# Reordering the seven-product q/k/v projection: z gates moved beside attention, operand sets built just before the products, per-tile head norms

A Trainium2 kernel in Tile, reviewed for correctness before it was run.

## The reference

~~~python
import jax, jax.numpy as jnp
from jax import lax
import numpy as np
D_MODEL = 1024
BATCH = 1
SEQ = 2048
DEPTH = 2
CHUNK = 64
PLE_DIM = 256
N_A = DEPTH // 2
N_B = DEPTH - N_A
POOL_WINDOWS = (2, 4, 8, 16)
N_POOL_GROUPS = len(POOL_WINDOWS)
POOL_GROUP_DIM = D_MODEL // N_POOL_GROUPS
POOL_WMAX = max(POOL_WINDOWS)
SB_HEADS = 16
SB_HEAD_DIM = D_MODEL // SB_HEADS
SB_SCALE = SB_HEAD_DIM ** -0.5
Q_BLOCK = 128
EPS = 1e-6
kernel_name = "yoco_pool_stickbreaking_hybrid"
def rms_norm(x, g):
    xf = x.astype(jnp.float32)
    y = xf * lax.rsqrt(jnp.mean(xf * xf, axis=-1, keepdims=True) + EPS)
    return (y * g.astype(jnp.float32)).astype(x.dtype)
def pool_mixer(h, w_in, w_group, scale, w_out):
    B, S, _ = h.shape
    u, z = jnp.split(h @ w_in, 2, axis=-1)
    u = u.reshape(B, S, N_POOL_GROUPS, POOL_GROUP_DIM)
    uf = u.astype(jnp.float32)
    cs = jnp.cumsum(uf, axis=1)
    cs_ext = jnp.pad(cs, ((0, 0), (POOL_WMAX, 0), (0, 0), (0, 0)))
    pos1 = jnp.arange(1, S + 1)
    means = []
    for g, w in enumerate(POOL_WINDOWS):
        lo = cs_ext[:, POOL_WMAX - w: POOL_WMAX - w + S, g]
        cnt = jnp.minimum(pos1, w).astype(jnp.float32)[None, :, None]
        means.append((cs[:, :, g] - lo) / cnt)
    pooled = (jnp.stack(means, axis=2) - uf).astype(h.dtype)
    mixed = jnp.einsum('bsgc,gcd->bsgd', pooled, w_group).reshape(B, S, D_MODEL) * scale
    return (mixed * jax.nn.silu(z)) @ w_out
def split_heads(t):
    B, S, _ = t.shape
    return t.reshape(B, S, SB_HEADS, SB_HEAD_DIM).transpose(0, 2, 1, 3)
def stick_breaking_attention(q, k, v):
    S = q.shape[2]
    outs = []
    for blk in range(S // Q_BLOCK):
        t0 = blk * Q_BLOCK
        L = t0 + Q_BLOCK
        logits = jnp.einsum('bhtd,bhsd->bhts', q[:, :, t0:L], k[:, :, :L]).astype(jnp.float32) * SB_SCALE
        t_idx = t0 + jnp.arange(Q_BLOCK)[:, None]
        s_idx = jnp.arange(L)[None, :]
        mask = s_idx < t_idx
        log_keep = jnp.where(mask, jax.nn.log_sigmoid(-logits), 0.0)
        later = lax.cumsum(log_keep, axis=log_keep.ndim - 1, reverse=True) - log_keep
        log_a = jax.nn.log_sigmoid(logits) + later
        a = jnp.where(mask, jnp.exp(log_a), 0.0)
        outs.append(jnp.einsum('bhts,bhsd->bhtd', a.astype(v.dtype), v[:, :, :L]))
    return jnp.concatenate(outs, axis=2)
def setup_inputs(seed: int = 0) -> dict:
    key = jax.random.key(seed)
    ks = jax.random.split(key, 20)
    D, C = D_MODEL, POOL_GROUP_DIM
    f32 = jnp.float32
    def nrm(k, shape, fan_in, gain=1.0):
        return jax.random.normal(k, shape, f32) * (gain * fan_in ** -0.5)
    def gain(k, shape):
        return 1.0 + 0.05 * jax.random.normal(k, shape, f32)
    return {
        "x": jax.random.normal(ks[0], (BATCH, SEQ, D), f32),
        "p": jax.random.normal(ks[1], (DEPTH, BATCH, SEQ, PLE_DIM), f32),
        "a_norm": gain(ks[2], (N_A, D)),
        "a_w_in": nrm(ks[3], (N_A, D, 2 * D), D),
        "a_w_group": nrm(ks[4], (N_A, N_POOL_GROUPS, C, C), C),
        "a_scale": gain(ks[5], (N_A, D)),
        "a_w_out": nrm(ks[6], (N_A, D, D), D, 0.5),
        "kv_norm": gain(ks[7], (D,)),
        "w_kv": nrm(ks[8], (D, 2 * D), D),
        "k_norm": gain(ks[9], (SB_HEAD_DIM,)),
        "b_norm": gain(ks[10], (N_B, D)),
        "b_w_in": nrm(ks[11], (N_B, D, 2 * D), D),
        "b_q_norm": gain(ks[12], (N_B, SB_HEAD_DIM)),
        "b_w_out": nrm(ks[13], (N_B, D, D), D, 0.5),
        "ple_w": nrm(ks[14], (DEPTH, PLE_DIM, D), PLE_DIM, 0.5),
        "ple_gate_w": nrm(ks[15], (DEPTH, D, D), D),
    }
def reference(x, p, a_norm, a_w_in, a_w_group, a_scale, a_w_out, kv_norm, w_kv, k_norm,
              b_norm, b_w_in, b_q_norm, b_w_out, ple_w, ple_gate_w):
    B, S, _ = x.shape
    k_sh = v_sh = None
    for i in range(DEPTH):
        if i < N_A:
            h = rms_norm(x, a_norm[i])
            x = x + pool_mixer(h, a_w_in[i], a_w_group[i], a_scale[i], a_w_out[i])
        else:
            j = i - N_A
            if j == 0:
                kv_in = rms_norm(x, kv_norm)
                k_all, v_all = jnp.split(kv_in @ w_kv, 2, axis=-1)
                k_sh = rms_norm(split_heads(k_all), k_norm)
                v_sh = split_heads(v_all)
            h = rms_norm(x, b_norm[j])
            q, z = jnp.split(h @ b_w_in[j], 2, axis=-1)
            q = rms_norm(split_heads(q), b_q_norm[j])
            o = stick_breaking_attention(q, k_sh, v_sh)
            o = o.transpose(0, 2, 1, 3).reshape(B, S, D_MODEL)
            x = x + (o * jax.nn.silu(z)) @ b_w_out[j]
        x = x + (p[i] @ ple_w[i]) * jax.nn.sigmoid(x @ ple_gate_w[i])
    return x
_drawn_inputs = setup_inputs
def setup_inputs(seed=0):
    import zlib
    import numpy as np
    out = dict(_drawn_inputs(seed))
    spreads = {}
    factors = {'a_norm': 3.169,
     'a_scale': 4.426,
     'kv_norm': 6.002,
     'k_norm': 8.0,
     'b_norm': 5.954,
     'b_q_norm': 8.0}
    for name, (base, spread) in spreads.items():
        noise = np.random.default_rng([zlib.crc32(name.encode()), seed]).standard_normal(out[name].shape)
        drawn = base * np.exp(spread * noise) if base else spread * noise
        out[name] = __import__('jax').numpy.asarray(drawn.astype(out[name].dtype))
    for name, factor in factors.items():
        out[name] = (out[name] * factor).astype(out[name].dtype)
    return out
~~~

## The kernel before

This version passed the check below.

Parts that the change does not touch are left out, as marked.

~~~python
import heapq
from collections import deque
from contextlib import ExitStack
import concourse.bass as bass
import concourse.tile as tile
from concourse import mybir
from concourse._compat import with_exitstack
from concourse.masks import make_identity
F32 = mybir.dt.float32
F32R = mybir.dt.float32r
AF = mybir.ActivationFunctionType
ALU = mybir.AluOpType
AX = mybir.AxisListType
P = 128
D = 1024
S = 2048
KT = D // P
NH = 16
HD = 64
W5 = 512
WB = 256
NSUB = S // W5
EPS = 1e-6
WIN = (2, 4, 8, 16)
HALO = 16
UNITS = 9
LAG_T, LAG_G = 3, 4
# ... lines 28 to 32 left out
def trunk_kernel(ctx, tc, x, p, a_norm, wu_t, wz_a, w_group, a_scale, a_w_out, kv_norm, w_kv,
                 k_norm, b_norm, b_w_q, b_w_z, b_q_norm, b_w_out, ple_a, ple_b, gate_a, gate_b, out):
    nc = tc.nc
    V, A, G = nc.vector, nc.scalar, nc.gpsimd
# ... lines 37 to 48 left out
    def after(n, do):
        heapq.heappush(waiting, (time["now"] + n, time["seq"], do))
        time["seq"] += 1
    def store(n, **k):
        after(n, lambda: nc.sync.dma_start(**k))
# ... lines 54 to 58 left out
    def pass_time(n=1):
        time["now"] += n
        while waiting and waiting[0][0] <= time["now"]:
            heapq.heappop(waiting)[2]()
    lag = []
    def timed(gen):
        for _ in gen:
            pass_time()
            n = state["until"]
            calm = state["solo"] or min(7, n // 2) <= state["since"] <= n - 3
            if lag and calm and time["now"] >= max(state["next"], lag[0][0]):
                lag.pop(0)[1]()
                state["next"] = time["now"] + 9
            yield
    def alone(gen):
        for _ in timed(gen):
            pass
    cp = ctx.enter_context(tc.tile_pool(name="cp", bufs=1))
    dram = ctx.enter_context(tc.tile_pool(name="dram", bufs=1, space=bass.MemoryType.DRAM))
    ident = cp.tile([P, P], F32, name="ident")
    make_identity(nc, ident)
    ones = cp.tile([P, 1], F32, name="ones")
    V.memset(ones, 1.0)
    floor = cp.tile([P, W5], F32, name="floor")
    V.memset(floor, 0.0)
    G.affine_select(out=floor[:, W5 - P :], in_=floor[:, W5 - P :], pattern=[[-1, P]], compare_op=ALU.is_gt,
                    fill=1.0, base=0, channel_multiplier=1)
    neghalf = cp.tile([P, 32], F32, name="neghalf")
    V.memset(neghalf, -0.5)
    rcnt = cp.tile([P, 4, HALO], F32, name="rcnt")
    for g, w in enumerate(WIN):
        V.memset(rcnt[:, g, :], 1.0 / w)
        for i in range(w - 1):
            V.memset(rcnt[:, g, i : i + 1], 1.0 / (i + 1))
    g_a = cp.tile([P, KT], F32, name="g_a")
    gains = cp.tile([P, 3 * KT], F32, name="gains")
    g_s, g_b, g_kv = (gains[:, i * KT : (i + 1) * KT] for i in range(3))
    gqk = cp.tile([P, 1], F32, name="gqk")
    gs = cp.tile([P, 2], F32, name="gs")
    halo = [[cp.tile([P, HALO], F32, name=f"halo{o}_{i}") for i in range(2)] for o in range(KT)]
    for o in range(KT):
        V.memset(halo[o][0], 0.0)
    def scratch(name, shape):
        return dram.tile(shape, F32, name=name)
    x2d = [[scratch(f"x2d{s}_{o}", [P, W5]) for o in range(KT)] for s in range(NSUB)]
    zd = [[scratch(f"zd{s}_{o}", [P, W5]) for o in range(KT)] for s in range(NSUB)]
    od = [[scratch(f"od{s}_{o}", [P, 2, W5]) for o in range(KT)] for s in range(NSUB)]
    qd = [[scratch(f"qd{s}_{h}", [2, HD, W5]) for h in range(NH)] for s in range(NSUB)]
    kd = [[scratch(f"kd{s}_{h}", [2, HD, W5]) for h in range(NH)] for s in range(NSUB)]
    vd = [[scratch(f"vd{s}_{b}", [8, P, 4, P]) for b in range(2)] for s in range(NSUB)]
    vraw = [scratch(f"vraw{b}", [S, W5]) for b in range(2)]
    pool = ctx.enter_context(tc.tile_pool(name="pool", bufs=2))
    psum = ctx.enter_context(tc.tile_pool(name="psum", bufs=2, space=bass.MemoryType.PSUM))
    def flat(tag, bufs, dt=F32):
        return lambda nm, dt=dt: pool.tile([P, W5], dt, tag=tag, name=nm, bufs=bufs)
    io_ = flat("io", 4)
    ring = deque([None] * 4, maxlen=4)
    def io(nm, owner=None):
        if ring[0] is not None:
            settle(ring[0])
        ring.append(owner)
        return io_(nm)
    tmp_ = lambda nm: pool.tile([P, HALO + W5], F32, tag="tmp", name=nm, bufs=6)
    tmp = lambda nm: tmp_(nm)[:, 0:W5]
    row = flat("row", 11)
    keyt = flat("kk", 2, F32R)
    valt = flat("vv", 2, F32R)
    qryt = flat("q", 4, F32R)
    ppt = flat("pp", 8)
    pair = lambda nm: pool.tile([P, 2, W5], F32R, tag="act", name=nm, bufs=17)
    t4 = lambda nm: pool.tile([P, 2, W5], F32R, tag="t4", name=nm, bufs=4)
    att = lambda nm: pool.tile([P, 2, W5], F32R, tag="at", name=nm, bufs=3)
    def bank(tag, nm):
        return psum.tile([P, W5], F32, tag=tag, name=nm, bufs={"psd": 3, "pso": 1}.get(tag, 2))
# ... lines 133 to 139 left out
    def rsqrt_mean(out_ap, ss, n, tag):
        w = ss.shape[-1]
        ms = pool.tile([P, w], F32, tag=tag + "ms", name="ms")
        G.tensor_scalar(out=ms, in0=ss, scalar1=1.0 / n, scalar2=EPS, op0=ALU.mult, op1=ALU.add)
        G.tensor_tensor(out=out_ap, in0=ms, in1=neghalf[:, 0:w], op=ALU.pow)
    def booted(ins):
        if state["boot"]:
            tc.keep_in_program_order(ins)
    def split(pr, src, lo, n=0):
        high = lambda: A.copy(out=half_of(pr, 0), in_=src)
        low = lambda: lo.tensor_tensor(out=half_of(pr, 1), in0=src, in1=f(half_of(pr, 0)), op=ALU.subtract)
# ... lines 151 to 160 left out
    held_split = tc.keep_in_program_order
    def put_split(pr, raw, kts, gain):
        if gain is None:
            held_split(A.copy(out=pr[:, 0], in_=raw))
# ... lines 165 to 172 left out
    def unit(key, src, kts, n, gain, keep):
        kk = len(kts)
        pr = pool.tile([P, 2, kk, n], F32R, tag="wpair", name="wpair", bufs=UNITS)
        if key in once:
            nc.sync.dma_start(out=f(pr), in_=once[key])
            return pr, kts
        raw = io("wraw", pr).rearrange("q (k n) -> q k n", k=kk)
        booted(nc.sync.dma_start(out=raw, in_=src[:, kts[0] : kts[-1] + 1]))
        def finish():
            put_split(pr, raw, kts, gain)
            if keep:
                store(70, out=once[key], in_=f(pr))
        if keep:
            once[key] = scratch(f"once{len(once)}", [P, 2, kk, n])
        if state["boot"]:
            later.append(finish)
        elif gain is not None:
            finish()
        else:
# ... lines 192 to 195 left out
    def settle(pr):
        finish = unsplit.pop(id(pr), None)
        if finish:
            finish()
    def pump():
        while wq["out"] < len(plan) and wq["out"] - wq["back"] < wq["cap"]:
            key, src, kts, n, gain, keep = plan[wq["out"]]
            if src is None and (key not in once or wq["out"] < first_chunk):
                return
            held.append(unit(key, src, kts, n, gain, keep))
            wq["out"] += 1
    def take(n):
        pump()
        return [held.popleft() for _ in range(n)]
    def give_back():
        wq["back"] += 1
        pump()
    PAIRS = [(0, 1), (2, 3), (4, 5), (6, 7)]
    KINDS = "vkq"
    PRODUCTS = ("p1", "p2", "p6", "p3", "p5", "p7", "p4")
    WHOLE = {"p1": (0, 0), "p2": (0, 4), "p3": (1, 4)}
    mixed = {(kind, name): scratch(f"mixed{kind}{name}", [P, 4, W5]) for kind in KINDS for name in PRODUCTS
             if name not in WHOLE}
    def plan_block(nm, src, b, gain=None, keep=False, order=PAIRS):
        for kts in order:
            plan.append(((nm, b, kts), None if src is None else src[b], kts, WB, gain, keep))
    def plan_kinds():
        for kind in KINDS:
            src, gain = {"q": (b_w_q, g_b), "k": (w_kv, g_kv), "v": (w_kv, g_kv)}[kind]
            b0 = 2 if kind == "v" else 0
            for name in PRODUCTS:
                for i in range(4):
                    if name in WHOLE:
                        b, k0 = WHOLE[name]
                        plan.append(((kind, name, i), src[b0 + b], (k0 + i,), W5, gain, False))
                    else:
                        plan.append(((kind, name, i), mixed[kind, name], (i,), W5, None, False))
    def plan_group(g):
        plan.append((("wg", g), w_group[g], (0, 1), WB, None, False))
    def plan_post():
        for b in range(4):
            plan_block("bo", b_w_out, b)
        for b in range(4):
            plan_block("bg", gate_b, b)
            plan_block("bl", ple_b, b, order=PAIRS[:1])
    def plan_a(s):
        for g in (3, 2, 1, 0):
            if s == 0:
                plan_group(g)
            plan_block("za", wz_a, g, g_a, True)
            plan_block("wf", None, g)
        for b in range(4):
            plan_block("ao", a_w_out, b, keep=True, order=PAIRS[::-1])
        for b in range(4):
            plan_block("ag", gate_a, b, keep=True)
            plan_block("al", ple_a, b, keep=True, order=PAIRS[:1])
    def plan_z():
        for b in range(4):
            plan_block("zb", b_w_z, b, g_b, True)
    plan_a(0)
    first_chunk = len(plan)
    plan_a(1)
    plan_z()
    plan_kinds()
    plan_z()
    plan_a(2)
    plan_a(3)
    plan_z()
    plan_kinds()
    plan_z()
    for c in range(NSUB):
        plan_post()
    def product(ps, us, acts, c0, back):
        n = len(acts)
        i = 0
        for u, kts in us:
            settle(u)
            for e, kt in enumerate(kts):
                hi, lo = (u[:, l, e, c0 : c0 + P] for l in range(2))
                T.matmul(ps, hi, half_of(acts[kt], 0), start=(i == 0), stop=False)
                yield
# ... lines 277 to 279 left out
                T.matmul(ps, lo, half_of(acts[kt], 0), start=False, stop=(i == n))
                if back and e == len(kts) - 1:
                    give_back()
                yield
    def product2(pss, us, acts):
        n = sum(len(kts) for _, kts in us)
        i = [0, 0]
        for part, back in ((us[:-1], False), (us[-1:], True)):
            for k in range(2):
                for u, kts in part:
                    settle(u)
                    for e, kt in enumerate(kts):
                        hi, lo = (u[:, l, e, k * P : k * P + P] for l in range(2))
                        T.matmul(pss[k], hi, half_of(acts[kt], 0), start=(i[k] == 0), stop=False)
# ... lines 294 to 302 left out
    def fold_load(g):
# ... lines 304 to 308 left out
        fold_split(g, raws)
    def fold_split(g, raws):
        parts = maps[g] = {}
        for h in range(2):
# ... lines 313 to 317 left out
    def fold(g):
        parts = maps.pop(g)
        (wg, _), = take(1)
        for kts in PAIRS:
# ... lines 322 to 329 left out
            pr = pool.tile([P, 2, 2, WB], F32R, tag="wpair", name="wpair", bufs=UNITS)
# ... lines 331 to 341 left out
    def bcast(r, nm):
# ... lines 343 to 345 left out
        rb = pool.tile([P, W5], F32, tag="rb", name="rb" + nm, bufs=2)
        A.copy(out=rb, in_=ps.rearrange("q j t -> q (j t)"))
        return rb
    def token_norm(total, nm):
        ps = turned()
        for j in range(4):
            T.matmul(ps[:, 0, j : j + 1], total[:, j * P : (j + 1) * P], ones, start=True, stop=True)
        return rooted(ps, nm)
    def rooted(ps, nm):
        ss = pool.tile([P, 4], F32, tag="ss" + nm, name="ss")
        A.copy(out=ss, in_=ps[:, 0, 0:4])
        r = pool.tile([P, 4], F32, tag="r" + nm, name="r")
        rsqrt_mean(r, ss, D, nm)
        return r
    def gather_squares(ck, nm, o, src):
        if o == 0:
            ck[nm] = row("acc") if nm == "acc1" else pool.tile([P, W5], F32, tag="acc", name="acc", bufs=1)
# ... lines 363 to 410 left out
    def warm():
        ps = bank("pso", "warm")
        for _ in range(3):
            T.matmul(ps, ident, floor, start=True, stop=True)
    def boot():
        state["hold"] = True
        load_first()
        warm()
        later.pop(0)()
        fold_split(3, first_u)
        run = fold(3)
        def folds(n):
            for _ in range(n):
                next(run, None)
        cast_first(range(4))
        folds(13)
        later.pop(0)()
        cast_first((4, 5))
        later.pop(0)()
        cast_first((6, 7))
        later.pop(0)()
        later.pop(0)()
        folds(36)
        for dst, v in ((g_s, a_scale), (g_b, b_norm), (g_kv, kv_norm), (gs[:, 0:1], k_norm), (gs[:, 1:2], b_q_norm)):
            nc.sync.dma_start(out=dst, in_=v)
        booted(V.scalar_tensor_tensor(out=gqk, in0=gs[:, 1:2], scalar=HD ** -0.5, in1=gs[:, 0:1],
                                      op0=ALU.mult, op1=ALU.mult))
    def prep(s):
        ck = chunk[s]
        ck["x"] = []
        for o in range(KT):
            xin = io("xin")
            nc.sync.dma_start(out=xin, in_=x[o * P : (o + 1) * P, s * W5 : (s + 1) * W5])
            pr = pair("xp") if o < 6 else (row("xh", F32R), row("xl", F32R))
            split(pr, xin, G)
            ck["x"].append(pr)
            gather_squares(ck, "acc1", o, xin)
            yield
        r = token_norm(ck["acc1"], "x")
        yield
        ck["rb1"] = bcast(r, "x")
        yield
    def gated_late(zr, sg):
        n = 0 if state["solo"] else 5
        late(n, lambda: A.activation(out=sg, in_=zr, func=AF.Sigmoid))
        after(n, lambda: G.tensor_tensor(out=zr, in0=zr, in1=sg, op=ALU.mult))
        if not n:
            pass_time(0)
    def silu(ps, rb):
        zr, sg = tmp("zr"), tmp("sg")
        V.tensor_tensor(out=zr, in0=ps, in1=rb, op=ALU.mult)
        gated_late(zr, sg)
        return zr
    def pooled(s, o, ps, zr):
        ck, g = chunk[s], o // 2
        win = WIN[g]
        ub, us = tmp_("ub"), tmp_("us")
        G.tensor_copy(out=ub[:, 0:HALO], in_=halo[o][s % 2])
        V.tensor_tensor(out=ub[:, HALO:], in0=ps, in1=ck["rb1"], op=ALU.mult)
        G.tensor_copy(out=halo[o][(s + 1) % 2], in_=ub[:, W5 : W5 + HALO])
        cur, lo, sh = ub, 0, 1
        while sh < win:
            lo += sh
            n = HALO + W5 - sh
            V.tensor_tensor(out=us[:, lo:][:, ::-1], in0=cur[:, lo:][:, ::-1], in1=cur[:, lo - sh : n][:, ::-1],
                            op=ALU.add)
            cur, sh = us, sh * 2
        if s == 0:
            t0 = pool.tile([P, HALO], F32, tag="t0", name="t0")
            V.tensor_tensor(out=t0, in0=us[:, HALO : 2 * HALO], in1=rcnt[:, g], op=ALU.mult)
        po = us[:, HALO:]
        V.scalar_tensor_tensor(out=po, in0=po, scalar=1.0 / win, in1=ub[:, HALO:], op0=ALU.mult, op1=ALU.subtract)
        if s == 0:
            V.tensor_tensor(out=po[:, 0:HALO], in0=t0, in1=ub[:, HALO : 2 * HALO], op=ALU.subtract)
        V.scalar_tensor_tensor(out=po, in0=po, scalar=g_s[:, o : o + 1], in1=zr, op0=ALU.mult, op1=ALU.mult)
        pr = pair("mp")
        split(pr, po, G if o > 1 else V, 10)
        ck["m"][o] = pr
    def hooked(gen, hooks):
# ... lines 490 to 515 left out
    def mixer(s):
# ... lines 517 to 521 left out
        for g in (3, 2, 1, 0)[s == 0 :]:
# ... lines 523 to 532 left out
            for k in range(2):
                ps = dense()
                yield from product(ps, us, ck["x"], k * P, k)
                pooled(s, 2 * g + k, ps, zs[k])
    def out_steps(acts, residual, ahead=lambda: None):
        res, requested = [], deque()
        def request(o):
# ... lines 540 to 572 left out
    def split_ple(l, c):
# ... lines 574 to 578 left out
        return ple
    def gate_steps(x1, ple, put, ahead=lambda: None):
        for b in range(4):
            us, ul = take(4), take(1)
# ... lines 583 to 587 left out
            for k in range(2):
                o = b + 4 * k
                xj = tmp("xj")
                G.tensor_tensor(out=xj, in0=f(x1[o][:, 0]), in1=f(x1[o][:, 1]), op=ALU.add)
                if pss:
                    ps = pss[k]
                else:
                    ps = dense()
                    yield from product(ps, us, x1, k * P, k)
                sg = tmp("sg")
                A.activation(out=sg, in_=ps, func=AF.Sigmoid)
                pl = dense()
                yield from product(pl, ul, ple, k * P, k)
                V.tensor_tensor(out=sg, in0=pl, in1=sg, op=ALU.mult)
                V.tensor_tensor(out=sg, in0=sg, in1=xj, op=ALU.add)
                put(o, sg)
    def valued(s, b, j, vr):
        vs = tmp("vs")
        r0 = s * W5 + j * P
        store(6, out=vraw[b][r0 : r0 + P], in_=vr)
# ... lines 608 to 616 left out
    def differences(s, b, j, vr, vs):
        G.tensor_tensor(out=vs, in0=vs, in1=vr, op=ALU.subtract)
        vs = vs.rearrange("q (h d) -> q h d", d=HD)
        vv = t4("vv").rearrange("q l (h d) -> q (l h d)", d=HD).rearrange("q (h l d) -> q h l d", l=2, d=HD)
        after(6, lambda: A.copy(out=vv[:, :, 0, :], in_=vs))
        after(6, lambda: G.tensor_tensor(out=vv[:, :, 1, :], in0=vs, in1=f(vv[:, :, 0, :]), op=ALU.subtract))
        store(24, out=vd[s][b][:, :, j, :].rearrange("h q n -> q h n"),
              in_=f(vv).rearrange("q h e d -> q h (e d)"))
    def keyed(s, kind, b, j, qs):
        if not j:
            chunk[s][kind, b] = [], pool.tile([P, 32], F32, tag="ssq", name="ssq")
        rows, ss = chunk[s][kind, b]
        sq = tmp("sqq")
        A.activation(out=sq, in_=qs, func=AF.Square)
        V.tensor_reduce(out=ss[:, 8 * j : 8 * j + 8], in_=sq.rearrange("q (h d) -> q h d", d=HD), op=ALU.add, axis=AX.X)
        rows.append(qs)
        if j < 3:
            return
        rq = pool.tile([P, 32], F32, tag="rq", name="rq")
        rsqrt_mean(rq, ss, HD, "q")
        for i, qs in enumerate(rows):
            q8 = qs.rearrange("q (h d) -> q h d", d=HD)
            V.tensor_tensor(out=q8, in0=q8, in1=rq[:, 8 * i : 8 * i + 8].unsqueeze(2).to_broadcast([P, 8, HD]),
                            op=ALU.mult)
        def finish(m):
            pt = turned()
            for i in range(4):
                T.transpose(pt[:, i, :], rows[i][:, m * P : (m + 1) * P], ident)
            pt = pt.rearrange("q j t -> q (j t)")
            hl = t4("hl")
            A.activation(out=f(hl[:, 1]), in_=pt, func=AF.Identity, scale=1.0 if kind == "k" else gqk)
            A.copy(out=hl[:, 0], in_=f(hl[:, 1]))
            G.tensor_tensor(out=hl[:, 1], in0=f(hl[:, 1]), in1=f(hl[:, 0]), op=ALU.subtract)
            for e in range(2):
                store(18, out=(kd if kind == "k" else qd)[s][8 * b + 2 * m + e].rearrange("l d n -> d l n"),
                      in_=f(hl)[e * HD : (e + 1) * HD])
            if kind == "q" and m == 3:
                after(20, lambda: marks.add((s, b)))
        for m in range(4):
            lag.append((time["now"] + 44, lambda m=m: finish(m)))
    def every(gen, n, side):
        i = 0
        for _ in gen:
            i += 1
            if i % n == 0:
                next(side, None)
            yield
    def put_x2(s):
        ck = chunk[s]
        def put(o, t):
            store(12, out=x2d[s][o], in_=t)
            gather_squares(ck, "acc2", o, t)
        return put
    def norm2(s):
        ck = chunk[s]
        def total():
            ck["r2"] = token_norm(ck["acc2"], "y")
        def spread():
            ck["rb2"] = bcast(ck["r2"], "y")
        lag.append((time["now"] + 24, total))
        lag.append((time["now"] + 48, spread))
    def gate_z(s, acts):
        def put(o, ps):
            sg, zr = tmp("sg"), tmp("zr")
            high = lambda: A.activation(out=sg, in_=ps, func=AF.Sigmoid)
            mult = lambda: V.tensor_tensor(out=zr, in0=ps, in1=sg, op=ALU.mult)
            if state["solo"]:
                high()
                mult()
            else:
                late(4, high, mult)
            store(24, out=zd[s][o], in_=zr)
        for b in range(4):
# ... lines 690 to 700 left out
    marks = set()
    sets = {}
    def home(n):
        if n < 3:
            t = att("xs")
            return t[:, 0], t[:, 1]
        make = ppt if n < 7 else qryt if n < 9 else keyt if n < 10 else valt
        return make("xs", F32R), make("xs", F32R)
    def scaled(s, kt, get):
        raw = get("xw")
        nc.sync.dma_start(out=raw, in_=x2d[s][kt])
        return raw, lambda: V.tensor_tensor(out=raw, in0=raw, in1=chunk[s]["rb2"], op=ALU.mult)
    def prefill(s):
        sets["p1"], sets["p2"] = [], []
        for kt in range(KT):
            raw, scale = scaled(s, kt, row)
            yield
            scale()
            pr = home(kt)
            split(pr, raw, G)
            sets["p1" if kt < 4 else "p2"].append(pr)
    def build(c0, c1):
        sets["p6"] = [home(8 + i) for i in range(3)]
        order = [(name, i) for i in range(4) for name in ("p5", "p7", "p3")]
        order += [("p6", 3)] + [("p4", i) for i in range(4)]
        for name, i in order:
            sets.setdefault(name, []).append(pair("xs")) if i else sets.update({name: [pair("xs")]})
        for i in range(4):
            loads = [scaled(c, kt, row) for c, kt in ((c0, i), (c1, i), (c1, 4 + i), (c0, 4 + i))]
            yield
            for _, scale in loads:
                scale()
            a11, a21, a22, a12 = (raw for raw, _ in loads)
            split(sets["p4"][i], a22, G)
            V.tensor_tensor(out=a22, in0=a21, in1=a22, op=ALU.add)
            split(sets["p5"][i], a22, G)
            V.tensor_tensor(out=a21, in0=a11, in1=a21, op=ALU.subtract)
            split(sets["p7"][i], a21, G)
            V.tensor_tensor(out=a11, in0=a22, in1=a11, op=ALU.subtract)
            split(sets["p6"][i], a11, G)
            V.tensor_tensor(out=a12, in0=a12, in1=a11, op=ALU.subtract)
            split(sets["p3"][i], a12, G)
    def mixtures():
        turn = 0
        for kind in KINDS:
            src, gain = {"q": (b_w_q, g_b), "k": (w_kv, g_kv), "v": (w_kv, g_kv)}[kind]
            b0 = 2 if kind == "v" else 0
            for i in range(4):
                w = [ppt("mx") for _ in range(4)]
                for n, t in enumerate(w):
                    nc.sync.dma_start(out=t, in_=src[b0 + n % 2][:, i + n // 2 * 4])
                yield
                for n, t in enumerate(w):
                    kt = i + n // 2 * 4
                    A.activation(out=t, in_=t, func=AF.Identity, scale=gain[:, kt : kt + 1])
                b11, b12, b21, b22 = w
                eng = (V, G)
# ... lines 758 to 761 left out
                turn += 1
                for name, t in (("p5", b11), ("p6", b22), ("p7", b12), ("p4", b21)):
                    store(16, out=mixed[kind, name][:, i], in_=t)
    def evacuate(c0, c1, kind, name, j, total, own, parts):
        done = lambda c, b, qs: valued(c, b, j, qs) if kind == "v" else keyed(c, kind, b, j, qs)
        add = lambda key, ps: V.tensor_tensor(out=parts[key, j], in0=ps, in1=parts[key, j], op=ALU.add)
        def copy(key, ps):
            parts[key, j] = row("qs")
            A.copy(out=parts[key, j], in_=ps)
        if name == "p2":
            copy("c11", own)
            add("c11", total)
            done(c0, 0, parts.pop(("c11", j)))
        elif name == "p6":
            copy("c12", total)
        elif name == "p3":
            add("c12", own)
        elif name == "p5":
            add("c12", own)
            copy("c22", own)
            done(c0, 1, parts.pop(("c12", j)))
        elif name == "p7":
            add("c22", total)
            done(c1, 1, parts.pop(("c22", j)))
        elif name == "p4":
            copy("c21", total)
            done(c1, 0, parts.pop(("c21", j)))
    def job(c0, c1):
        for kind in KINDS:
            totals, parts = [], {}
            for name in PRODUCTS:
                us = take(4)
                for j in range(4):
                    tk = slice(j * P, (j + 1) * P)
                    if name == "p1":
                        totals.append(bank("psd" if j < 3 else "pso", "total"))
                    apart = name in ("p2", "p3", "p5")
                    ps = bank("psl", "own") if apart else totals[j]
                    for i, (u, _) in enumerate(us):
                        settle(u)
                        for xh, wh in ((0, 0), (1, 0), (0, 1)):
                            T.matmul(ps, half_of(sets[name][i], xh)[:, tk], u[:, wh, 0],
                                     start=((apart or name == "p1") and i == 0 and xh == wh),
                                     stop=(i == 3 and wh == 1), skip_group_check=not apart)
                            if j == 3 and wh:
                                give_back()
                            yield
                    evacuate(c0, c1, kind, name, j, totals[j], ps, parts)
    def reload(s, n):
        prs = chunk[s].setdefault("x2", [])
        for kt in range(n):
            raw, scale = scaled(s, kt, io)
            yield
            scale()
            pr = pair("x2")
            split(pr, raw, G)
            prs.append(pr)
    def mixed_part(s, side=(), every_n=40):
        ck = chunk[s]
        side = iter(side)
        def body():
            yield from mixer(s)
            ck["x1"] = yield from out_steps(ck["m"], lambda o: x[o * P : (o + 1) * P, s * W5 : (s + 1) * W5],
                                            lambda: load_ple(0, s))
        yield from every(body(), every_n, side)
        for _ in side:
            pass
    def gated_part(s, side, every_n):
        ple = split_ple(0, s)
        yield from every(gate_steps(chunk[s]["x1"], ple, put_x2(s)), every_n, side)
        for _ in side:
            pass
        norm2(s)
    def settled_lag():
        while lag:
            lag.pop(0)[1]()
    def pair_part(c0, c1):
        side = build(c0, c1)
        yield from every(gate_z(c0, sets["p1"] + sets["p2"]), 40, side)
        for _ in side:
            pass
        state["hold"] = True
        total = len(KINDS) * len(PRODUCTS) * 48
        side = reload(c1, 4)
        for n, _ in enumerate(job(c0, c1)):
            if n >= total - 56 and n % 8 == 0:
                next(side, None)
            yield
        for _ in side:
            pass
        chunk[c1]["x2"] += sets["p4"]
    heads = {}
    def load_heads(c, n):
        og = heads.setdefault(c, [])
        for h2 in range(len(og), n):
            pr = last.get("pair") if (c, h2) == (NSUB - 1, KT - 1) else None
            if pr is None:
                pr = pair("og")
                nc.sync.dma_start(out=f(pr), in_=od[c][h2])
            og.append(pr)
    def post(c):
        load_heads(c, KT)
        x3 = yield from out_steps(heads[c], lambda o: x2d[c][o], lambda: load_ple(1, c))
        ple = split_ple(1, c)
        ahead = (lambda: load_heads(c + 1, 6)) if c + 2 < NSUB else lambda: None
        yield from gate_steps(x3, ple, lambda o, t: store(
            14, out=out[o * P : (o + 1) * P, c * W5 : (c + 1) * W5], in_=t), ahead)
    def opening():
        yield from mixed_part(0)
        yield from gated_part(0, prep(1), 22)
        yield from mixed_part(1, mixtures(), 42)
        yield from gated_part(1, prefill(0), 26)
        settled_lag()
        yield from pair_part(0, 1)
    def beside_first():
        yield from every(gate_z(1, chunk[1]["x2"]), 18, chunk[2].setdefault("side", prep(2)))
        for _ in chunk[2]["side"]:
            pass
        yield from mixed_part(2)
        yield from gated_part(2, prep(3), 22)
        yield from mixed_part(3)
    def middle():
        yield from gated_part(3, prefill(2), 26)
        settled_lag()
        yield from pair_part(2, 3)
    def beside_second():
        yield from gate_z(3, chunk[3]["x2"])
        for c in range(NSUB - 1):
            yield from post(c)
    kept = []
    def keep(key, src, kts):
        raw = io("kraw").rearrange("q (k n) -> q k n", k=2)
        nc.sync.dma_start(out=raw, in_=src[:, kts[0] : kts[-1] + 1])
        pr = t4("kp").rearrange("q l (k n) -> q l k n", k=2)
        put_split(pr, raw, kts, None)
        d = once[key] = scratch(f"once{len(once)}", [P, 2, 2, WB])
        store(44, out=d, in_=f(pr))
    for b in range(4):
        for kts in PAIRS:
            kept.append((("bo", b, kts), b_w_out[b], kts))
            kept.append((("bg", b, kts), gate_b[b], kts))
        kept.append((("bl", b, PAIRS[0]), ple_b[b], PAIRS[0]))
    def load_q(c, h):
        qa, qb = qryt("qa"), qryt("qb")
        nc.sync.dma_start(out=f(qa), in_=qd[c][h].rearrange("l d n -> (l d) n"))
        left = [0, 1]
        def swap():
            while left:
                l = left.pop()
                tc.keep_in_program_order(A.copy(out=qb[(1 - l) * HD : (2 - l) * HD], in_=qa[l * HD : (l + 1) * HD]))
        return qa, qb, swap
    def load_k(kc, h):
# ... lines 914 to 920 left out
    def load_ends(c, b):
        en = pool.tile([P, 4, 4], F32, tag="en", name="en")
# ... lines 923 to 993 left out
    def begin(i):
        c, h, kc = slots[i]
        until((c, h // 8))
        if kc == c:
            if h % 8 == 0:
                ends[c, h // 8] = load_ends(c, h // 8)
            os = head["os"] if h % 2 else pool.tile([P, W5], F32, tag="os", name="os", bufs=2)
# ... lines 1001 to 1003 left out
    def begin_v(i):
        c, h, kc = slots[i]
        active[i]["v"] = load_v(kc, h)
    def attend(first, end, stream, share):
        beside["run"] = run = timed(stream)
        state["solo"], state["hold"] = False, True
# ... lines 1010 to 1015 left out
        for n in range(2 * (end - first) + LAG_G + 1):
            (i, j), (i2, j2), (i3, j3) = ((first + m // 2, m % 2) for m in (n, n - LAG_T, n - LAG_G))
            both = lambda h: (2 * h, 2 * h + 1)
            if first <= i3 < end:
                for kt in both(j3):
                    gather(active[i3], kt)
                if j3:
                    active.pop(i3)
            lows = [turn(active[i2], kt) for kt in both(j2)] if first <= i2 < end else []
            scans = []
            if i < end:
                if j == 0 and i + 1 < end:
                    begin(i + 1)
                elif j == 0 and end == len(slots):
                    load_heads(NSUB - 1, 6)
                scans = [front(active[i], jj) for jj in both(j)]
                st = active[i]
                if st["diag"] and j == 0 and st["h"] % 8 < 7 and st["c"]:
                    queries[st["c"], st["h"] + 1] = load_q(st["c"], st["h"] + 1)
                if j and i + 1 < end:
                    active[i + 1]["q"][2]()
            if j2 == 1 and first - 1 <= i2 < end - 1:
                begin_v(i2 + 1)
            for do in lows + scans:
                do()
            owed += share(n)
            state["since"], state["until"] = 0, int(owed)
            while owed >= 1.0:
                state["since"] += 1
                next(run, None)
                owed -= 1.0
                count += 1
                if count % 42 == 0 and kept:
                    keep(*kept.pop(0))
        for _ in run:
            pass
        state["solo"], state["hold"] = True, False
    FIRST = NH * 3
    boot()
    alone(opening())
    attend(0, FIRST, beside_first(), lambda n: (1584.0 - 44) / (2 * FIRST + LAG_G + 1))
    while kept:
        keep(*kept.pop(0))
        pass_time(50)
    alone(middle())
    attend(FIRST, len(slots), beside_second(),
           lambda n: (1488.0 - 44) / (2 * (len(slots) - FIRST) + LAG_G + 1))
    pass_time(100)
    load_heads(NSUB - 1, KT)
    alone(post(NSUB - 1))
    pass_time(100)
    assert not kept and wq["out"] == len(plan)
_OUTS = [((1024, 2048), 'float32')]
def _laid_out(inputs):
    import numpy as np
    def blocks(w, n):
# ... lines 1072 to 1081 left out
    return {
# ... lines 1083 to 1092 left out
        "k_norm": column(np.tile(a["k_norm"], 2)),
# ... lines 1094 to 1096 left out
        "b_q_norm": column(np.tile(a["b_q_norm"][0], 2)),
        "b_w_out": blocks(a["b_w_out"][0], 256),
        "ple_a": halves(a["ple_w"][0]),
        "ple_b": halves(a["ple_w"][1]),
        "gate_a": halves(a["ple_gate_w"][0]),
        "gate_b": halves(a["ple_gate_w"][1]),
    }
def kernel(**inputs):
# ... lines 1105 to 1111 left out
    for name, a in _laid_out(inputs).items():
        a = _np.ascontiguousarray(a)
        arrays[f"in_{name}_dram"] = a
        args.append(nc.dram_tensor(f"in_{name}_dram", a.shape, _mybir.dt.from_np(a.dtype), kind="ExternalInput").ap())
    for i, (shape, dtype) in enumerate(_OUTS):
        dt = _mybir.dt.from_np(_np.dtype(dtype))
        args.append(nc.dram_tensor(f"out_{i}_dram", shape, dt, kind="ExternalOutput").ap())
# ... lines 1119 to 1124 left out
~~~

## The change

The change moves the z-gate matmuls of the first chunk of each pair out of the solo phase and into the work beside attention. `pair_part` then runs only the seven-product projection. First-chunk rows scaled in `prefill` are kept in SBUF for `build`, which reloads only the second chunk, and the A22 operands are made while the products run. For the first kind, p5 moves ahead of p6 and p3, `own` results rotate over the PSUM tags `psl`, `psl`, `psa`, and head norms are computed per token tile. Beside attention, `prep` issues its norm through the lag queue.

~~~diff
--- before.py
+++ after.py
@@ -82,9 +82,9 @@
     floor = cp.tile([P, W5], F32, name="floor")
     V.memset(floor, 0.0)
     G.affine_select(out=floor[:, W5 - P :], in_=floor[:, W5 - P :], pattern=[[-1, P]], compare_op=ALU.is_gt,
                     fill=1.0, base=0, channel_multiplier=1)
-    neghalf = cp.tile([P, 32], F32, name="neghalf")
+    neghalf = cp.tile([P, 8], F32, name="neghalf")
     V.memset(neghalf, -0.5)
     rcnt = cp.tile([P, 4, HALO], F32, name="rcnt")
     for g, w in enumerate(WIN):
         V.memset(rcnt[:, g, :], 1.0 / w)
@@ -212,8 +212,9 @@
         pump()
     PAIRS = [(0, 1), (2, 3), (4, 5), (6, 7)]
     KINDS = "vkq"
     PRODUCTS = ("p1", "p2", "p6", "p3", "p5", "p7", "p4")
+    FIRST_PRODUCTS = ("p1", "p2", "p5", "p6", "p3", "p7", "p4")
     WHOLE = {"p1": (0, 0), "p2": (0, 4), "p3": (1, 4)}
     mixed = {(kind, name): scratch(f"mixed{kind}{name}", [P, 4, W5]) for kind in KINDS for name in PRODUCTS
              if name not in WHOLE}
     def plan_block(nm, src, b, gain=None, keep=False, order=PAIRS):
@@ -222,9 +223,9 @@
     def plan_kinds():
         for kind in KINDS:
             src, gain = {"q": (b_w_q, g_b), "k": (w_kv, g_kv), "v": (w_kv, g_kv)}[kind]
             b0 = 2 if kind == "v" else 0
-            for name in PRODUCTS:
+            for name in FIRST_PRODUCTS if kind == KINDS[0] else PRODUCTS:
                 for i in range(4):
                     if name in WHOLE:
                         b, k0 = WHOLE[name]
                         plan.append(((kind, name, i), src[b0 + b], (k0 + i,), W5, gain, False))
@@ -246,23 +247,23 @@
             plan_block("wf", None, g)
         for b in range(4):
             plan_block("ao", a_w_out, b, keep=True, order=PAIRS[::-1])
         for b in range(4):
-            plan_block("ag", gate_a, b, keep=True)
-            plan_block("al", ple_a, b, keep=True, order=PAIRS[:1])
+            plan_block("ag", gate_a, b)
+            plan_block("al", ple_a, b, order=PAIRS[:1])
     def plan_z():
         for b in range(4):
             plan_block("zb", b_w_z, b, g_b, True)
     plan_a(0)
     first_chunk = len(plan)
     plan_a(1)
+    plan_kinds()
     plan_z()
-    plan_kinds()
     plan_z()
     plan_a(2)
     plan_a(3)
+    plan_kinds()
     plan_z()
-    plan_kinds()
     plan_z()
     for c in range(NSUB):
         plan_post()
     def product(ps, us, acts, c0, back):
@@ -445,12 +446,17 @@
             split(pr, xin, G)
             ck["x"].append(pr)
             gather_squares(ck, "acc1", o, xin)
             yield
-        r = token_norm(ck["acc1"], "x")
-        yield
-        ck["rb1"] = bcast(r, "x")
-        yield
+        if state["solo"]:
+            ck["rb1"] = bcast(token_norm(ck["acc1"], "x"), "x")
+            return
+        def total():
+            ck["r1"] = token_norm(ck["acc1"], "x")
+        def spread():
+            ck["rb1"] = bcast(ck["r1"], "x")
+        lag.append((time["now"] + 12, total))
+        lag.append((time["now"] + 24, spread))
     def gated_late(zr, sg):
         n = 0 if state["solo"] else 5
         late(n, lambda: A.activation(out=sg, in_=zr, func=AF.Sigmoid))
         after(n, lambda: G.tensor_tensor(out=zr, in0=zr, in1=sg, op=ALU.mult))
@@ -622,23 +628,20 @@
         after(6, lambda: G.tensor_tensor(out=vv[:, :, 1, :], in0=vs, in1=f(vv[:, :, 0, :]), op=ALU.subtract))
         store(24, out=vd[s][b][:, :, j, :].rearrange("h q n -> q h n"),
               in_=f(vv).rearrange("q h e d -> q h (e d)"))
     def keyed(s, kind, b, j, qs):
-        if not j:
-            chunk[s][kind, b] = [], pool.tile([P, 32], F32, tag="ssq", name="ssq")
-        rows, ss = chunk[s][kind, b]
+        q8 = qs.rearrange("q (h d) -> q h d", d=HD)
         sq = tmp("sqq")
         A.activation(out=sq, in_=qs, func=AF.Square)
-        V.tensor_reduce(out=ss[:, 8 * j : 8 * j + 8], in_=sq.rearrange("q (h d) -> q h d", d=HD), op=ALU.add, axis=AX.X)
+        ss = pool.tile([P, 8], F32, tag="ssq", name="ssq")
+        rq = pool.tile([P, 8], F32, tag="rq", name="rq")
+        V.tensor_reduce(out=ss, in_=sq.rearrange("q (h d) -> q h d", d=HD), op=ALU.add, axis=AX.X)
+        rsqrt_mean(rq, ss, HD, "q")
+        V.tensor_tensor(out=q8, in0=q8, in1=rq.unsqueeze(2).to_broadcast([P, 8, HD]), op=ALU.mult)
+        rows = chunk[s].setdefault((kind, b), [])
         rows.append(qs)
         if j < 3:
             return
-        rq = pool.tile([P, 32], F32, tag="rq", name="rq")
-        rsqrt_mean(rq, ss, HD, "q")
-        for i, qs in enumerate(rows):
-            q8 = qs.rearrange("q (h d) -> q h d", d=HD)
-            V.tensor_tensor(out=q8, in0=q8, in1=rq[:, 8 * i : 8 * i + 8].unsqueeze(2).to_broadcast([P, 8, HD]),
-                            op=ALU.mult)
         def finish(m):
             pt = turned()
             for i in range(4):
                 T.transpose(pt[:, i, :], rows[i][:, m * P : (m + 1) * P], ident)
@@ -710,37 +713,45 @@
         raw = get("xw")
         nc.sync.dma_start(out=raw, in_=x2d[s][kt])
         return raw, lambda: V.tensor_tensor(out=raw, in0=raw, in1=chunk[s]["rb2"], op=ALU.mult)
     def prefill(s):
-        sets["p1"], sets["p2"] = [], []
+        sets["raw"], sets["p1"], sets["p2"] = [], [], []
         for kt in range(KT):
             raw, scale = scaled(s, kt, row)
             yield
             scale()
             pr = home(kt)
             split(pr, raw, G)
+            sets["raw"].append(raw)
             sets["p1" if kt < 4 else "p2"].append(pr)
-    def build(c0, c1):
-        sets["p6"] = [home(8 + i) for i in range(3)]
-        order = [(name, i) for i in range(4) for name in ("p5", "p7", "p3")]
-        order += [("p6", 3)] + [("p4", i) for i in range(4)]
-        for name, i in order:
-            sets.setdefault(name, []).append(pair("xs")) if i else sets.update({name: [pair("xs")]})
+    def build(s):
+        for name in ("p5", "p7", "p3", "p6", "p4"):
+            sets[name] = []
+        raws = sets.pop("raw")
         for i in range(4):
-            loads = [scaled(c, kt, row) for c, kt in ((c0, i), (c1, i), (c1, 4 + i), (c0, 4 + i))]
-            yield
-            for _, scale in loads:
-                scale()
-            a11, a21, a22, a12 = (raw for raw, _ in loads)
-            split(sets["p4"][i], a22, G)
+            (a21, scale1), (a22, scale2) = scaled(s, i, tmp), scaled(s, 4 + i, tmp)
+            a11, a12 = raws[i], raws[4 + i]
+            for name in ("p5", "p7", "p3"):
+                sets[name].append(pair("xs"))
+            sets["p6"].append(home(8 + i) if i < 3 else pair("xs"))
+            scale1()
+            scale2()
             V.tensor_tensor(out=a22, in0=a21, in1=a22, op=ALU.add)
-            split(sets["p5"][i], a22, G)
+            split(sets["p5"][i], a22, V)
             V.tensor_tensor(out=a21, in0=a11, in1=a21, op=ALU.subtract)
-            split(sets["p7"][i], a21, G)
             V.tensor_tensor(out=a11, in0=a22, in1=a11, op=ALU.subtract)
             split(sets["p6"][i], a11, G)
             V.tensor_tensor(out=a12, in0=a12, in1=a11, op=ALU.subtract)
             split(sets["p3"][i], a12, G)
+            split(sets["p7"][i], a21, G)
+            yield
+        for i in range(4):
+            raw, scale = scaled(s, 4 + i, tmp)
+            yield
+            scale()
+            sets["p4"].append(pair("xs"))
+            split(sets["p4"][i], raw, G)
+            yield
     def mixtures():
         turn = 0
         for kind in KINDS:
             src, gain = {"q": (b_w_q, g_b), "k": (w_kv, g_kv), "v": (w_kv, g_kv)}[kind]
@@ -771,33 +782,36 @@
         if name == "p2":
             copy("c11", own)
             add("c11", total)
             done(c0, 0, parts.pop(("c11", j)))
-        elif name == "p6":
-            copy("c12", total)
-        elif name == "p3":
-            add("c12", own)
-        elif name == "p5":
-            add("c12", own)
-            copy("c22", own)
-            done(c0, 1, parts.pop(("c12", j)))
+        elif name in ("p6", "p3", "p5"):
+            if name == "p5":
+                copy("c22", own)
+            key, ps = "c12", total if name == "p6" else own
+            add(key, ps) if (key, j) in parts else copy(key, ps)
+            parts["n", j] = parts.get(("n", j), 0) + 1
+            if parts["n", j] == 3:
+                done(c0, 1, parts.pop((key, j)))
         elif name == "p7":
             add("c22", total)
             done(c1, 1, parts.pop(("c22", j)))
         elif name == "p4":
             copy("c21", total)
             done(c1, 0, parts.pop(("c21", j)))
     def job(c0, c1):
+        owns = [0]
         for kind in KINDS:
             totals, parts = [], {}
-            for name in PRODUCTS:
+            for name in FIRST_PRODUCTS if kind == KINDS[0] else PRODUCTS:
                 us = take(4)
                 for j in range(4):
                     tk = slice(j * P, (j + 1) * P)
                     if name == "p1":
                         totals.append(bank("psd" if j < 3 else "pso", "total"))
                     apart = name in ("p2", "p3", "p5")
-                    ps = bank("psl", "own") if apart else totals[j]
+                    if apart:
+                        owns[0] += 1
+                    ps = bank(("psl", "psl", "psa")[owns[0] % 3], "own") if apart else totals[j]
                     for i, (u, _) in enumerate(us):
                         settle(u)
                         for xh, wh in ((0, 0), (1, 0), (0, 1)):
                             T.matmul(ps, half_of(sets[name][i], xh)[:, tk], u[:, wh, 0],
@@ -806,11 +820,11 @@
                             if j == 3 and wh:
                                 give_back()
                             yield
                     evacuate(c0, c1, kind, name, j, totals[j], ps, parts)
-    def reload(s, n):
+    def reload(s):
         prs = chunk[s].setdefault("x2", [])
-        for kt in range(n):
+        for kt in range(KT):
             raw, scale = scaled(s, kt, io)
             yield
             scale()
             pr = pair("x2")
@@ -835,22 +849,22 @@
     def settled_lag():
         while lag:
             lag.pop(0)[1]()
     def pair_part(c0, c1):
-        side = build(c0, c1)
-        yield from every(gate_z(c0, sets["p1"] + sets["p2"]), 40, side)
-        for _ in side:
-            pass
         state["hold"] = True
         total = len(KINDS) * len(PRODUCTS) * 48
-        side = reload(c1, 4)
+        side = build(c1)
+        for _ in range(4):
+            next(side)
+        back = reload(c0)
         for n, _ in enumerate(job(c0, c1)):
-            if n >= total - 56 and n % 8 == 0:
+            if n >= 120 and n % 10 == 0:
                 next(side, None)
+            if n >= total - 58 and n % 6 == 0:
+                next(back, None)
             yield
-        for _ in side:
+        for _ in back:
             pass
-        chunk[c1]["x2"] += sets["p4"]
     heads = {}
     def load_heads(c, n):
         og = heads.setdefault(c, [])
         for h2 in range(len(og), n):
@@ -873,20 +887,25 @@
         yield from gated_part(1, prefill(0), 26)
         settled_lag()
         yield from pair_part(0, 1)
     def beside_first():
-        yield from every(gate_z(1, chunk[1]["x2"]), 18, chunk[2].setdefault("side", prep(2)))
-        for _ in chunk[2]["side"]:
-            pass
+        yield from z_part(0, reload(1))
+        yield from z_part(1, prep(2))
         yield from mixed_part(2)
         yield from gated_part(2, prep(3), 22)
         yield from mixed_part(3)
+    def z_part(s, side=()):
+        side = iter(side)
+        yield from every(gate_z(s, chunk[s]["x2"]), 18, side)
+        for _ in side:
+            pass
     def middle():
         yield from gated_part(3, prefill(2), 26)
         settled_lag()
         yield from pair_part(2, 3)
     def beside_second():
-        yield from gate_z(3, chunk[3]["x2"])
+        yield from z_part(2, reload(3))
+        yield from z_part(3)
         for c in range(NSUB - 1):
             yield from post(c)
     kept = []
     def keep(key, src, kts):
@@ -1052,15 +1071,15 @@
         state["solo"], state["hold"] = True, False
     FIRST = NH * 3
     boot()
     alone(opening())
-    attend(0, FIRST, beside_first(), lambda n: (1584.0 - 44) / (2 * FIRST + LAG_G + 1))
+    attend(0, FIRST, beside_first(), lambda n: (1776.0 - 44) / (2 * FIRST + LAG_G + 1))
     while kept:
         keep(*kept.pop(0))
         pass_time(50)
     alone(middle())
     attend(FIRST, len(slots), beside_second(),
-           lambda n: (1488.0 - 44) / (2 * (len(slots) - FIRST) + LAG_G + 1))
+           lambda n: (1680.0 - 44) / (2 * (len(slots) - FIRST) + LAG_G + 1))
     pass_time(100)
     load_heads(NSUB - 1, KT)
     alone(post(NSUB - 1))
     pass_time(100)
~~~

## The check

The check is the build for the chip, then a run in the instruction-level simulator with its race detector on. The run must end, and the outputs must be finite and agree with the reference within bounds. The ways it can end:

A. it passes
B. a data race: two accesses to the same memory (SBUF, PSUM or DRAM) that nothing orders, a PSUM bank conflict among them
C. a semaphore race: a wait that different increments can meet, or an increment or clear that is not ordered with a wait and can change what the wait sees
D. deadlock or hang: instructions wait on each other for ever, whether the build finds the cycle, the simulator stops, or the run times out
E. NaN or inf turns up in an output or on the way
F. wrong values: finite, but they differ from the reference by more than the check allows
G. a read of memory that was never written or still holds another tile's data, or an access out of bounds
H. the build refuses the kernel: no space, an operand or instruction that the hardware rules do not allow, or a check of the builder such as low-precision accumulation
I. the chip stops the program with an error

## The review, before the run

**Weight order.** `plan_a(1)`, `plan_kinds()`, then two `plan_z()` match `job(0,1)`, `z_part(0)`, `z_part(1)`. The second half matches too. Both loops choose `FIRST_PRODUCTS` by the same test. Safe.

**Reuse of `once` for zb.** The second z pass loads each unit 16 units, about 192 steps, after the first. The split copy is stored 70 steps after `finish()`. Safe.

**Algebra.** In order p1, p2, p5, p6, p3, p7, p4, c11 reads the total after p1. c12 collects M5, then M1+M6, then M3, and `parts["n", j] == 3` fires once. c22 is M5 plus the total after p7. The in-place build gives S1, S3, S2 and S4 correctly. Safe.

**PSUM.** The totals hold three `psd` banks and the one `pso` bank. `own` uses other banks, so its `start` flags cannot clear a total's written-bits. Safe.

**Slots.**
- `row`: eight of eleven are held by `sets["raw"]`, and their last readers come before the products. Three stay free for the first `qs` tiles.
- `act`: 4+4+4 pairs, one p6 pair and four p4 pairs make 17. `reload(c0)` starts at n=954, after the last uses of p3, p5 and p6[3], which is nine pairs for eight tiles.
- `rb`: rb2 of both chunks fill two slots. The next rb1 waits only for `reload(c0)`. Safe.

**p4 operands.** The eight remaining `next(side)` calls fall at n=120 to 190. p4 is first read at n=288. Safe.

**Lagged rb1.** Beside attention the queue pops about once per 17-step round. For `prep(2)` the entries come due near steps 366 and 378, so `spread` runs near 378. The first `silu` comes after the first product of `mixer(2)`, near 408. It is narrow but holds if the hidden lines of `mixer` do not read `rb1` at entry.

**keyed.** `ss`, `rq` and `neghalf` are all 8 wide, and the four-wide norms still fit. Safe.

**x2d store against load: least trusted.** `put_x2` does not issue its store at once. `store(12, out=x2d[s][o], in_=t)` pushes it on `waiting` for `time["now"] + 12`. Only `pass_time` issues it, and in this phase that means one tick per yield.

The last act of `gate_steps` is `put(7, sg)`, with no yield after it. `gated_part(1)` then drains a side generator without ticking and calls `norm2`. `settled_lag()` also has no `pass_time`. Next comes `pair_part(0, 1)`, which does

`for _ in range(4): next(side)`

before its first yield. Each call runs `scaled(s, i, tmp), scaled(s, 4 + i, tmp)` for s = c1, and `scaled` issues `dma_start(out=raw, in_=x2d[s][kt])` immediately. The fourth call reads x2d[1][3] and x2d[1][7].

The store of x2d[1][7] is due 12 ticks after `put(7)`, and zero ticks have passed. The load therefore precedes the only write of that tile in program order. If the hidden branch computes both gate products first (`pss`), put(3) is only 6 ticks old and x2d[1][3] is missing too.

Dependencies follow program order. The scheduler can only make the late store wait for this read; it cannot supply the data. The old code ran `build` under `every(gate_z(...), 40, side)`, so its first load came 40 ticks later, past the 12. `prefill(0)` reads the earlier chunk and is safe. `pair_part(2, 3)` after `gated_part(3)` repeats the fault.

The read hits DRAM scratch never written. It is refused as such, or NaN enters S1, S3 and the sets built from them.

Chances: A 7%, B 2%, C 1%, D 7%, E 20%, F 4%, G 53%, H 5%, I 1%.

Forecast: G

## The result

The version produced NaN or inf.

~~~text
NonfiniteError: x2d1_7_148 has 65536 nan elements, 100%
~~~

## The repair

A later version passed the same check. Against the failing version:

~~~diff
--- before.py
+++ after.py
@@ -844,18 +844,19 @@
         ple = split_ple(0, s)
         yield from every(gate_steps(chunk[s]["x1"], ple, put_x2(s)), every_n, side)
         for _ in side:
             pass
         norm2(s)
     def settled_lag():
         while lag:
             lag.pop(0)[1]()
     def pair_part(c0, c1):
+        pass_time(12)
         state["hold"] = True
         total = len(KINDS) * len(PRODUCTS) * 48
         side = build(c1)
         for _ in range(4):
             next(side)
         back = reload(c0)
         for n, _ in enumerate(job(c0, c1)):
             if n >= 120 and n % 10 == 0:
                 next(side, None)
~~~

## Why

**The lines.** `put_x2` does not issue its store. It calls `store(12, out=x2d[s][o], in_=t)`, which pushes a lambda onto `waiting` for `time["now"] + 12`. In the printed lines only `pass_time` issues it, and `alone(opening())` calls `pass_time` once per yield through `timed`. The new `pair_part` begins with `side = build(c1)` and `for _ in range(4): next(side)`, before its own first yield. In the new `build`, each of those calls runs `scaled(s, i, tmp), scaled(s, 4 + i, tmp)`, and `scaled` issues `nc.sync.dma_start(out=raw, in_=x2d[s][kt])` at once.

**Order of events for the first pair.** In `gate_steps` the last trip is b = 3, k = 1, so o = 7. `put(7, sg)` queues the store of x2d[1][7], due 12 ticks later, and no yield follows. Control returns to `gated_part(1, prefill(0), 26)`, whose drain `for _ in side: pass` does not yield outward. `norm2` only appends to `lag`. The printed lines of `settled_lag` call no `pass_time`. Then `pair_part(0, 1)` calls `next(side)` four times with s = 1. The loads are traced in the order x2d[1][0], [4], [1], [5], [2], [6], [3], [7].

The load of x2d[1][7] is thus traced while its store is still queued. Dependencies follow the order of tracing, so the later store can only be made to wait for this read. Each x2d tile has its own name in a pool with `bufs=1`, so no earlier tile left data there. The memory was never written, and the simulator holds NaN in it. A tile `[P, W5]` has 128 × 512 = 65536 elements, which is the message's "65536 nan elements, 100%". The whole tile was unwritten; this is not a numerical blow-up.

**Why the old code passed.** It ran `build` under `every(gate_z(...), 40, side)`, so its first load came at the fortieth step, well after 12 ticks.

**The repair.** It is one line, `pass_time(12)` at the head of `pair_part`. The clock moves on by 12, and the loop pops every entry with `waiting[0][0] <= time["now"]`. The store queued by `put(7)` is due at exactly that value, so it is traced before the loads, which then depend on it. This cures the fault. Sitting inside `pair_part`, it also covers `pair_part(2, 3)`, which follows `gated_part(3, ...)` with the same code. The margin is zero: the 12 matches the 12 in `put_x2`, and raising only the latter would bring the fault back (not run).

**Not involved.** The plan order, `FIRST_PRODUCTS`, the rotation of `own` over PSUM tags, the per-tile head norms and the lagged rb1 are unchanged by the repair, and the later version passed.

**What stays open.** The message names only x2d[1][7]. That fits x2d[1][3] having been stored in time: if the k = 1 product is run separately, it gives at least two yields for each of eight k-tiles, which is 16 ticks. The lines that set `pss` are left out, so this is not settled.

## On a chip

Yes: the program itself places the load before the only store of that tile, so a chip would read whatever that DRAM scratch held, NaN or not. Such data would enter the p5, p6 and p3 operands for i = 3 and could spoil the projections silently; data left by an earlier run on the same inputs could even hide the fault. This rests on the code; no chip run is shown.

## The review in hindsight

The review named the cause, the exact tile and the missing ticks, but forecast G where the result was E, which it had given 20%. The deciding step was right: "The store of x2d[1][7] is due 12 ticks after `put(7)`, and zero ticks have passed."

The letter went wrong at "It is refused as such, or NaN enters". Here the read of the never-written scratch was not refused as such. `scratch(f"x2d{s}_{o}", [P, W5])` makes each one a tile of its own in a DRAM pool, and no earlier tile left data there. This never-written F32 DRAM scratch read as NaN, and that points to E.

The words "NaN enters S1, S3" hold for S3 only if x2d[1][3] was missing too, which the review had made conditional and which stays open. S3 is `a11 - a21`, and a21 for i = 3 is x2d[1][3], not x2d[1][7]. With only tile 7 missing, the tainted sets are p5, p6 and p3, while p7 stays clean.

## What to carry to other kernels

Where a kernel queues stores on a software clock, the order of tracing decides what a load sees, and dependency tracking cannot supply a store that is traced later. When a change moves a consumer to the start of a phase, count the ticks between the last queued store and the first load, and look for drains that do not advance the clock. If the delay had been hidden by a phase that the change moves away, flush the queue explicitly at the boundary. A message of 100% NaN in a scratch tile is a reason to check for a read before its write before suspecting the arithmetic.
